# A change to a kernel

A Trainium2 kernel in raw Bass. Each change is traced through the code before it is run; then its result is given, and at the end why.

## The inputs

From the reference program:

~~~python
D_MODEL = 1024
BATCH = 1
SEQ = 128
DEPTH = 2
DEC_BATCH = 1
DEC_SEQ = 128
PAST_LEN = 128
GRID_W = 64
N_LAYERS_A = (DEPTH + 1) // 2
N_LAYERS_B = DEPTH // 2
A_HEADS = 8
A_DQK = 128
A_DV = 256
A_QK = A_HEADS * A_DQK
A_VW = A_HEADS * A_DV
A_IN_COLS = 2 * A_QK + 2 * A_VW + 4 * A_HEADS
A_CONV = 5
A_CHUNK = 64
B_CONV = 31
D_FF = 3584
N_EXPERTS = 8
TOP_K = 2
EPS = 1e-6
POS_THETA = 10000.0
kernel_name = 'hybrid_mlstm_conformer_diffusion_step'
_drawn_inputs = setup_inputs
def setup_inputs(seed: int = 0) -> dict:
    key = jax.random.key(seed)
    ks = jax.random.split(key, 32)
    nrm = lambda k, shape, s: jax.random.normal(k, shape, jnp.float32) * s
    gain = lambda k, shape: 1.0 + nrm(k, shape, 0.02)
    D = D_MODEL
    return {
        'x_prompt': nrm(ks[0], (BATCH, SEQ, D), 1.0),
        'x_sample': nrm(ks[1], (DEC_BATCH, DEC_SEQ, D), 1.0),
        'state_C': nrm(ks[2], (DEC_BATCH, N_LAYERS_A, 2, A_HEADS, A_DQK, A_DV), 0.5),
        'state_n': nrm(ks[3], (DEC_BATCH, N_LAYERS_A, 2, A_HEADS, A_DQK), 0.5),
        'state_m': nrm(ks[4], (DEC_BATCH, N_LAYERS_A, 2, A_HEADS), 1.0),
        'c': nrm(ks[5], (DEC_BATCH, D), 1.0),
        'c_ctx': nrm(ks[6], (D,), 1.0),
        'w_ada': nrm(ks[7], (DEPTH, D, 6 * D), 0.5 * D ** -0.5),
        'b_ada': nrm(ks[8], (DEPTH, 6 * D), 0.02),
        'norm_mix': gain(ks[9], (DEPTH, D)),
        'norm_ffn': gain(ks[10], (DEPTH, D)),
        'a_w_in': nrm(ks[11], (N_LAYERS_A, D, A_IN_COLS), D ** -0.5),
        'a_w_conv': nrm(ks[12], (N_LAYERS_A, A_CONV, 2 * A_QK), A_CONV ** -0.5),
        'a_b_gate': jnp.array([0.0, 3.0, 0.0, 3.0], jnp.float32)[None, :, None]
                    + nrm(ks[13], (N_LAYERS_A, 4, A_HEADS), 0.1),
        'a_gn': gain(ks[14], (N_LAYERS_A, A_VW)),
        'a_w_out': nrm(ks[15], (N_LAYERS_A, A_VW, D), A_VW ** -0.5),
        'b_w_pw1': nrm(ks[16], (N_LAYERS_B, D, 2 * D), D ** -0.5),
        'b_w_dw': nrm(ks[17], (N_LAYERS_B, B_CONV, D), B_CONV ** -0.5),
        'b_b_dw': nrm(ks[18], (N_LAYERS_B, D), 0.02),
        'b_norm': gain(ks[19], (N_LAYERS_B, D)),
        'b_w_pw2': nrm(ks[20], (N_LAYERS_B, D, D), D ** -0.5),
        'ff_w1': nrm(ks[21], (N_LAYERS_A, D, 2 * D_FF), D ** -0.5),
        'ff_w2': nrm(ks[22], (N_LAYERS_A, D_FF, D), D_FF ** -0.5),
        'moe_router': nrm(ks[23], (N_LAYERS_B, D, N_EXPERTS), D ** -0.5),
        'moe_w1': nrm(ks[24], (N_LAYERS_B, N_EXPERTS, D, 2 * D_FF), D ** -0.5),
        'moe_w2': nrm(ks[25], (N_LAYERS_B, N_EXPERTS, D_FF, D), D_FF ** -0.5),
        'norm_out': gain(ks[26], (D,)),
    }
def setup_inputs(seed=0):
    import zlib
    import numpy as np
    out = dict(_drawn_inputs(seed))
    spreads = {}
    factors = {'state_C': 4.525,
     'state_n': 8.0,
     'state_m': 6.698,
     'norm_ffn': 4.118,
     'a_gn': 6.973,
     'b_b_dw': 8.0,
     'b_norm': 6.695,
     'norm_out': 2.791}
    for name, (base, spread) in spreads.items():
        noise = np.random.default_rng([zlib.crc32(name.encode()), seed]).standard_normal(out[name].shape)
        drawn = base * np.exp(spread * noise) if base else spread * noise
        out[name] = __import__('jax').numpy.asarray(drawn.astype(out[name].dtype))
    for name, factor in factors.items():
        out[name] = (out[name] * factor).astype(out[name].dtype)
    return out
~~~

## The kernel

This version passes the check below. Parts that the changes do not touch are left out, as marked.

~~~python
import numpy as np
import concourse.bass as bass
from concourse import mybir
from contextlib import ExitStack
P = 128
D = 1024
KD = D // P
G = 2
T = G * P
HEADS = 8
DV = 256
DVA = DV + 1
DIR = 2
FF = 3584
FC = FF // P
EXPERTS = 8
# ... lines 17 to 19 left out
Q_SCALE = float(P) ** -0.5
ROWS = 32 * (DIR - 1) + HEADS
# ... lines 22 to 24 left out
MIX = 2048
ADA_TILES = 4
ADA_COLS = 512
# ... lines 28 to 43 stand in the diff
    return ST_PW1 + s + (ada_beside(s - 1) - ADA_FIRST - ADA_MID)
ST_PW2 = ST_PW1 + N_PW1 + ADA_LAST
N_PW2 = 4
# ... lines 47 to 63 left out
CUTS = len(EXPERT_ROWS) // CUT
W_BUFS = 4
FF_CUTS = 2 * FC
# ... lines 67 to 73 stand in the diff
V_GN = V_NFFN + 2 * KD
V_BDW = V_GN + 2 * KD
V_BNORM = V_BDW + KD
V_ACONV = V_BNORM + KD
V_BCONV = V_ACONV + A_TAPS * 2 * KD
V_COND = V_BCONV + B_TAPS * KD
V_ALL = V_COND + KD * G
# ... lines 81 to 88 left out
OVER = (2 * G * P - 1) // (P + 1)
ITEMS = EXPERTS + OVER
ZEROED = ITEMS + 1 + OVER
def mlstm_conformer_kernel(nc, vecs, consts, rowc, x_in, pos, w_gate, w_router, mix, ff, moe, c0, norm_out,
# ... lines 93 to 98 left out
    with ctx:
# ... lines 100 to 106 left out
        hT = sb("hT", P, KD, T)
        gate_b = sb("gate_b", P, G * D)
        so = sb("so", P, 2 * HEADS, T)
        vec = sb("vec", P, V_ALL)
# ... lines 111 to 123 left out
        small = sb("small", P, 16)
# ... lines 125 to 129 left out
        xg = nc.dram_tensor("xg", [(ITEMS + 1) * P, D], f32)
        yg = nc.dram_tensor("yg", [(ITEMS + 1) * P, D], f32)
        work = first.enter_context(nc.sbuf_tensor("work", [P, WORK], f32))
        at = [0]
        def carve(*shape, rows=P):
            n = int(np.prod(shape))
            a = work[0:rows, at[0]:at[0] + n]
            at[0] += n
            assert at[0] <= WORK
            if len(shape) == 1:
                return a
# ... lines 141 to 148 stand in the diff
        nat = carve(8, P, rows=ROWS)
        col = carve(6, ROWS)
        kscale = carve(2, ROWS)
        kw = carve(DIR, P)
        qcs = carve(DIR, DVA)
        nm = carve(DIR, DVA)
        h0 = carve(DV)
# ... lines 156 to 168 stand in the diff
        at[0] = 0
        fe = carve(2, T)
        fd = carve(T)
        pad31 = carve(KD, G, P + B_TAPS - 1)
        cv = carve(KD, T)
        odd = carve(T)
        z = carve(KD, T)
# ... lines 176 to 179 left out
        at[0] = 0
# ... lines 181 to 184 left out
        at[0] = 0
# ... lines 186 to 199 left out
        at[0] = 0
        work = hT[:, :, :].rearrange("p k t -> p (k t)")
        gain_out = work[:, 0:D]
        th = carve(ROW)
        sg = carve(ROW)
        hid_tok = carve(ROW)
        more = OVER + 1
# ... lines 207 to 213 stand in the diff
        ones = cst[:, C_ONE:C_ONE + P]
        mask = cst[:, C_MASK:C_MASK + DIR * P].rearrange("p (d t) -> p d t", d=DIR)
# ... lines 216 to 228 left out
        hT_hi = hg[:, :, :, :].rearrange("p a k t -> p (a k t)").rearrange("p (k t) -> p k t", t=T)
        hT_lo = [hid[:, 2:4, :].rearrange("p a (k t) -> p (a k) t", t=T), part("hT_lo", P, KD // 2, T)[:, :, :]]
# ... lines 231 to 236 stand in the diff
        stage_used = sem("stage_used")
        cond_exp, cond_ready, silu_zero = sem("cond_exp"), sem("cond_ready"), sem("silu_zero")
# ... lines 239 to 243 left out
        mod_ready, ada_out, ada_turned = sem("mod_ready"), sem("ada_out"), sem("ada_turned")
        gates_psum, gate_raw, gate_abs, gate_ln = sem("gates_psum"), sem("gate_raw"), sem("gate_abs"), sem("gate_ln")
        gate_M, gate_exps, nat_ready, cols_psum, cols_ready = (sem("gate_M"), sem("gate_exps"), sem("nat_ready"),
                                                               sem("cols_psum"), sem("cols_ready"))
        memsets = sem("memsets")
        proj_out, conv_done, qk_exp, qk_done, so_ready = (sem("proj_out"), sem("conv_done"), sem("qk_exp"),
                                                          sem("qk_done"), sem("so_ready"))
        front, tmp_ready, p_ready, s_ready, kw_ready = (sem("front"), sem("tmp_ready"), sem("p_ready"),
                                                        sem("s_ready"), sem("kw_ready"))
        num_done, qc_used, num_used, hn_ready = sem("num_done"), sem("qc_used"), sem("num_used"), sem("hn_ready")
        c0_in = [sem("c0_in0"), sem("c0_in1")]
        c_stored = [sem("c_stored0"), sem("c_stored1")]
# ... lines 256 to 267 left out
        zeros_ready, xg_zeroed, dest_ready, xg_stored = (sem("zeros_ready"), sem("xg_zeroed"), sem("dest_ready"),
# ... lines 269 to 276 left out
            return n % SLOTS
        def ada_stage(a):
# ... lines 279 to 289 stand in the diff
        def _(sp):
            def load(src, base, count, width, first=0):
                def one(n, row, j):
                    sp.wait_ge(stage_used, n - SLOTS + 1)
                    sp.dma_start(ring[:, slot(base + j), 0:width],
                                 src[bass.ds(row, 1), :, :].rearrange("o p n -> (o p) n")
                                 ).then_inc(loaded[slot(base + j)], 16)
# ... lines 297 to 305 left out
            sp.dma_start(vec[:, :], vecs).then_inc(vec_in, 16)
            for n in range(SLOTS):
# ... lines 308 to 311 left out
                sp.dma_start(ring[:, n, 0:MIX], mix[n]).then_inc(loaded[n], 16)
# ... lines 313 to 335 left out
        def _(pool):
            pool.memset(zeros, 0.0).then_inc(zeros_ready, 1)
            pool.memset(half[:, :], -0.5)
            pool.memset(silu_c[:, :, :], 0.0).then_inc(silu_zero, 1)
            pool.memset(vaug[:, :, :, DV:DVA], 1.0).then_inc(memsets, 1)
            pool.wait_ge(memsets, 1)
            pool.wait_ge(x_ready, 1)
# ... lines 343 to 353 stand in the diff
            def norm_root(q):
                pool.wait_ge(ss_ready, q + 1)
                pool.wait_ge(ss1_ready, q + 1)
                pool.tensor_scalar(mean[:, :], ss[:, :], EPS, None, ALU.add).then_inc(mean_ready, 1)
# ... lines 358 to 363 left out
            for it in range(ITS):
                h, g = it // 2, it % 2
                pool.wait_ge(hs_squared, it + 1)
                pool.tensor_scalar(mean[:, 0:1], small[:, 4:5], EPS, None, ALU.add).then_inc(mean_ready, 1)
                roots[0] += 1
                pool.wait_ge(mean_ready, roots[0])
                pool.tensor_tensor(small[:, 6:7], mean[:, 0:1], half[:, 0:1], ALU.pow).then_inc(hs_root, 1)
# ... lines 371 to 376 stand in the diff
            norm_root(2)
            norm_root(3)
            pool.wait_ge(xg_zeroed, 16 * ZEROED)
# ... lines 380 to 388 left out
            pool.dma_start(xi, xg[0:P, :]).then_inc(xi_in, 16)
            pool.wait_ge(plan_ready, 1)
            items = pool.value_load(plan[0:1, 0:1], min_val=EXPERTS, max_val=ITEMS)
            with pool.Fori(0, items) as i:
                pool.wait_ge(gathered, i + 1)
                pool.dma_start(xi, xg[bass.ds((i + 1) * P, P), :]).then_inc(xi_in, 16)
            pool.wait_ge(yg_stored, items * 16 + 16)
            pool.tensor_tensor(mean[:, :], half[:, :], half[:, :], ALU.add).then_inc(all_stored, 1)
# ... lines 397 to 405 left out
        def _(act):
            n_chain = [0]
            def link(ins):
                n_chain[0] += 1
                ins.then_inc(act_chain, 1)
                act.wait_ge(act_chain, n_chain[0])
# ... lines 412 to 426 left out
            def turn_out(q):
                for b in range(2):
# ... lines 429 to 431 left out
                    for i in range(4):
                        k = 4 * b + i
                        act.activation(hT[:, k, 0:P], ps[:, YB + b, i * P:(i + 1) * P], ACT.Identity,
                                       scale=scl[:, q, k, 0:1], bias=mod[:, 3 * q, k, 0:1]).then_inc(hT0_ready, 1)
            def gate_copies(q):
                for i in range(4):
# ... lines 438 to 440 left out
                    act.activation(gate[:, i // 2, (i % 2) * 512:(i % 2 + 1) * 512], ps[:, i, :],
                                   ACT.Copy).then_inc(gateb_ready, 1)
            def ada_evict(w, stage):
                act.wait_ge(stage_used, stage + 1)
                if w >= 1:
                    act.wait_ge(ada_turned, w)
                act.activation(ada_rows, ps[:, MODB, :], ACT.Copy).then_inc(ada_out, 1)
            act.wait_ge(cst_in, 16)
            square_sum(0)
            act.activation(xn[:, 0, :], x[:, 0, :], ACT.Copy, scale=rstd[:, 0:1]).then_inc(xn0_ready, 1)
# ... lines 451 to 454 left out
            for w in range(2):
                act.activation(rt[:, w, :, :], ps[0:ROWS, MISC, w * T:(w + 1) * T], ACT.Identity,
                               bias=rc[:, w:w + 1]).then_inc(gate_raw, 1)
            act.wait_ge(gate_abs, 1)
            link(act.activation(rt[:, 5, :, :], rt[:, 4, :, :], ACT.Exp))
            act.activation(rt[:, 6, :, :], rt[:, 5, :, :], ACT.Ln, bias=cst[0:ROWS, C_ONE:C_ONE + 1]).then_inc(gate_ln, 1)
            act.wait_ge(gate_M, 1)
# ... lines 462 to 492 stand in the diff
                if it == 0:
                    act.wait_ge(cols_ready, 1)
                for d in range(DIR):
                    r = 32 * d + h
# ... lines 497 to 527 stand in the diff
            def ff_high(c, j):
                n = ST_FF + c
                act.wait_ge(loaded[slot(n)], 16 * (n // SLOTS + 1))
                if c >= 2:
                    if j == 0:
                        act.wait_ge(front_used, c - 1)
                    else:
                        act.wait_ge(stage_used, ST_FF + c - 1)
# ... lines 536 to 541 stand in the diff
                ff_high(0, j)
            norm_turn(1)
            for b in range(2):
# ... lines 545 to 547 left out
                act.activation(hT_hi[:, ks, :], hT[:, ks, :], ACT.Copy).then_inc(hT_hi_ready, 1)
# ... lines 549 to 558 left out
            for s in range(N_PW1):
                act.wait_ge(stage_used, pw1_stage(s) + 1)
                act.activation(fe[:, s % 2, :], ps[:, UB + s % 2, T:2 * T], ACT.Tanh, scale=0.5).then_inc(glu_exp, 1)
# ... lines 562 to 631 left out
            for i in range(2):
                act.wait_ge(c_stored[i], 16 * (HEADS // 2))
        @block.vector
        def _(dve):
            n_chain = [0]
            def link(ins):
                n_chain[0] = n_chain[0] + 1
                ins.then_inc(dve_chain, 1)
                dve.wait_ge(dve_chain, n_chain[0])
            STT, TT, TS = dve.scalar_tensor_tensor, dve.tensor_tensor, dve.tensor_scalar
# ... lines 642 to 645 left out
            TT(silu_c[:, :, 0:G], vec[:, V_COND:V_COND + KD * G].rearrange("p (k g) -> p k g", g=G),
               ce[:, :].rearrange("p (k g) -> p k g", g=G), ALU.mult).then_inc(cond_ready, 1)
            dve.wait_ge(x_in_s, 16)
            dve.wait_ge(pos_in, 16)
            TT(x[:, 1, :], x[:, 1, :], gate[:, 1, :], ALU.add).then_inc(x_ready, 1)
# ... lines 651 to 657 stand in the diff
                         bias.unsqueeze(3).to_broadcast([P, 4, ADA_TILES, G]), ALU.add)
                v = next((v for v in (2 * w, 2 * w + 1) if v % 3 == 1), None)
                if v is None:
                    ins.then_inc(mod_ready, 1)
                else:
                    link(ins)
                    q = v // 3
                    gain = V_NMIX + (q // 2) * KD if q % 2 == 0 else V_NFFN + (q // 2) * KD
                    STT(scl[:, q, :, :], mod[:, v, :, :], 1.0, vec[:, gain:gain + KD].unsqueeze(2).to_broadcast([P, KD, G]),
                        ALU.add, ALU.mult).then_inc(mod_ready, 1)
            def square_sum(q):
                dve.tensor_tensor_reduce(out=xn[:, 1, :], in0=x[:, 1, :], in1=x[:, 1, :], scale=1.0 / D, scalar=0.0,
                                         op0=ALU.mult, op1=ALU.add, accum_out=ss[:, 1:2]).then_inc(ss1_ready, 1)
                dve.wait_ge(rstd_ready, q + 1)
            def norm(q):
                dve.wait_ge(x_ready, q + 1)
                square_sum(q)
                TS(xn[:, 1, :], x[:, 1, :], rstd[:, 1:2], None, ALU.mult).then_inc(xn1_ready, 1)
            def norm_turn(q):
                if q > 0:
                    norm(q)
                for b in range(2):
# ... lines 680 to 682 left out
                    for i in range(4):
                        k = 4 * b + i
                        TS(hT[:, k, P:T], ps[:, YB + 2 + b, i * P:(i + 1) * P], scl[:, q, k, 1:2], mod[:, 3 * q, k, 1:2],
                           ALU.mult, ALU.add).then_inc(hT1_ready, 1)
# ... lines 687 to 689 left out
            dve.wait_ge(gate_raw, 2)
# ... lines 691 to 693 left out
            STT(rt[:, 4, :, :], rt[:, 3, :, :], -1.0, rt[:, 3, :, :], ALU.mult, ALU.min).then_inc(gate_abs, 1)
# ... lines 695 to 702 left out
            link(TS(small[0:ROWS, 0:1], row[:, 6, P - 1:P], -1.0, None, ALU.mult))
            TT(rt[:, 4, :, :], rt[:, 3, :, :], row[:, 6:8, :], ALU.add).then_inc(gate_M, 1)
            dve.wait_ge(gate_M, 1)
            dve.tensor_copy(small[0:ROWS, 1:2], rt[:, 4, 0, P - 1:P]).then_inc(m_ready, 1)
            dve.wait_ge(gate_exps, 3)
# ... lines 708 to 719 stand in the diff
                    if t < A_TAPS - 1:
                        link(ins)
# ... lines 722 to 744 stand in the diff
                   ALU.add).then_inc(tmp_ready, 1)
            def out_gate(it):
                h, g = it // 2, it % 2
                dve.wait_ge(hT_back, it + 1)
                for c in range(2):
                    f = 2 * h + c
                    o = so[:, f, g * P:(g + 1) * P]
# ... lines 752 to 785 stand in the diff
                else:
                    src = nm
# ... lines 788 to 807 stand in the diff
                gv = gate_b[:, 0:G * D].rearrange("p (b n) -> p b n", b=4)
                for b in range(4):
                    ins = STT(gv[:, b, :], gv[:, b, :], scale, ps[:, YB + b, :], ALU.mult, ALU.mult)
                link(ins)
                TT(x[:, :, :], x[:, :, :], gate, ALU.add).then_inc(x_ready, 1)
# ... lines 813 to 821 left out
            for b in range(2):
                ks = slice(4 * b, 4 * b + 4)
                dve.wait_ge(hT_hi_ready, b + 1)
                TT(hT_lo[b], hT[:, ks, :], hT_hi[:, ks, :].bitcast(f32), ALU.subtract).then_inc(hT_lo_ready, 1)
# ... lines 826 to 840 left out
            for s in range(N_PW1):
# ... lines 842 to 849 left out
                for t in range(B_TAPS):
                    w = vec[:, V_BCONV + t * KD + s:V_BCONV + t * KD + s + 1]
                    src, to = pad31[:, s, :, t:t + P], even_odd[t % 2]
# ... lines 853 to 970 left out
            STT(xn[:, 1, :], x[:, 1, :], rstd[:, 1:2], no, ALU.mult, ALU.mult).then_inc(fin_ready, 1)
# ... lines 972 to 974 left out
        def _(pe):
            def arrived(n, j=None):
                j = n if j is None else j
                sl = slot(j)
                turn = n // SLOTS if isinstance(n, int) else None
                assert turn is not None
                pe.wait_ge(loaded[sl], 16 * (turn + 1))
                return ring[:, sl, :]
            def ada(a, n):
                w = arrived(n)
                k = a % KD
                if k == 0 and a >= KD:
                    pe.wait_ge(ada_out, a // KD)
                for j in range(ADA_TILES):
                    ins = pe.matmul(ps[32 * j:32 * j + 32, MODB, :], silu_c[:, k, :],
                                    w[:, j * ADA_COLS:(j + 1) * ADA_COLS], start=(k == 0), stop=(k == KD - 1))
# ... lines 991 to 1002 stand in the diff
                turned_out(q)
            def turn(q):
# ... lines 1005 to 1015 left out
            def tokens(f, k, g):
                return f[:, k, g * P:(g + 1) * P]
# ... lines 1018 to 1022 left out
            ada_turn(0)
            turned_out(0)
            pe.wait_ge(late_in, 48)
            for w in range(2):
                for k in range(KD):
# ... lines 1028 to 1106 stand in the diff
                if q == 0:
                    pe.wait_ge(mod_ready, (ADA_FIRST + ADA_MID) // KD)
                if q == 2:
                    pe.wait_ge(mod_ready, ADA_STAGES // KD)
# ... lines 1111 to 1289 left out
def kernel(**inputs):
# ... lines 1291 to 1309 left out
    def columns(w, width):
        n = w.shape[1] // width
        return w.reshape(KD, P, n, width).transpose(2, 1, 0, 3).reshape(n, P, KD * width)
    def rows_of(w, per):
        n = w.shape[0] // P // per
        return w.reshape(n, per, P, D).transpose(0, 2, 1, 3).reshape(n, P, per * D)
    ada = a["w_ada"].reshape(2, KD, P, 3, ADA_WIDE).transpose(0, 3, 1, 2, 4).reshape(ADA_STAGES, P, ADA_WIDE)
# ... lines 1317 to 1324 stand in the diff
    ff = swiglu(a["ff_w1"][0], a["ff_w2"][0])
    moe = np.empty((EXPERTS, FC, P, PER, ROW), np.float32)
    for e in range(EXPERTS):
        w1 = a["moe_w1"][0, e].reshape(KD, P, 2, GROUPS, ROW)
        w2 = a["moe_w2"][0, e].reshape(GROUPS, GC, P, 2, ROW)
        for r, (kind, q, k, half) in enumerate(EXPERT_ROWS):
# ... lines 1331 to 1350 left out
~~~

## The check

Each version is built for the chip and then run in the instruction-level simulator with its race detector on. The run must end, and the outputs must be finite and agree with the reference within bounds. A version can fail by a data race, a semaphore race, a deadlock, NaN or inf, wrong values, a read of memory that it has not written, or a refusal by the build. The simulator fills memory that was never written with NaN and refuses most reads of bytes that still belong to an earlier tile.

## Change 1, to the kernel above

~~~diff
--- before.py
+++ after.py
@@ -28,16 +28,30 @@
 ADA_WIDE = ADA_TILES * ADA_COLS
 ADA_STAGES = 2 * 6 * D // ADA_WIDE * KD
 ADA_FIRST = KD
-ST_IN = ADA_FIRST
-N_IN = 24
-ST_ADA = ST_IN + N_IN
+N_IN = 3 * HEADS
 ADA_LAST = 2 * KD
 ADA_MID = ADA_STAGES - ADA_FIRST - ADA_LAST
-ST_OUT = ST_ADA + ADA_MID
+ST_OUT = ADA_FIRST + N_IN + ADA_MID
 N_OUT = 8
 ST_FF = ST_OUT + N_OUT
 ST_PW1 = ST_FF + FC
 N_PW1 = 8
+ITS = G * HEADS
+ADA_TAIL = 5
+def ada_through(it):
+    return ADA_FIRST + min(it + 1, ITS - 2) + ADA_TAIL * max(it + 3 - ITS, 0)
+assert ada_through(ITS - 1) == ADA_FIRST + ADA_MID
+def in_beside(it):
+    h, g = it // 2, it % 2
+    if h + 1 == HEADS:
+        return []
+    return [3 * h + 4, 3 * h + 5] if g else [3 * h + 3]
+MIXER = [("in", s) for s in range(3)]
+for _it in range(ITS):
+    MIXER += [("in", s) for s in in_beside(_it)]
+    MIXER += [("ada", a) for a in range(ada_through(_it - 1), ada_through(_it))]
+IN_STAGE = [ADA_FIRST + MIXER.index(("in", s)) for s in range(N_IN)]
+ADA_AT = {a: ADA_FIRST + MIXER.index(("ada", a)) for a in range(ADA_FIRST, ADA_FIRST + ADA_MID)}
 def ada_beside(s):
     return ADA_FIRST + ADA_MID + ADA_LAST * (s + 1) // N_PW1
 def pw1_stage(s):
@@ -67,7 +81,6 @@
 FRONT = CUT * ROW // P
 def behind(row):
     return min(row // CUT + W_BUFS, CUTS)
-ITS = G * HEADS
 V_ADA = 0
 V_NMIX = V_ADA + 2 * 6 * KD
 V_NFFN = V_NMIX + 2 * KD
@@ -141,8 +154,8 @@
             names = "abcd"[:len(shape)]
             return a.rearrange(f"p ({' '.join(names)}) -> p {' '.join(names)}",
                                **{k: v for k, v in zip(names, shape)})
-        qkT = carve(2 * HEADS, T)
-        vaug = carve(G, HEADS, DVA)
+        qkT = carve(2, 2, T)
+        vaug = carve(2, G, DVA)
         c0b = carve(2, DIR, DVA)
         stc = carve(2, DIR, DVA)
         row = carve(8, P, rows=ROWS)
@@ -156,13 +169,12 @@
         hs = carve(DV)
         hn = carve(DV)
         hsq = carve(DV)
-        shared = at[0]
         tmp = carve(2, DIR, P)
         pe_ = carve(2, DIR, P)
         sT = carve(2, DIR, P)
-        at[0] = shared
         ca = carve(2, 2, T)
         eq = carve(2, 2, T)
+        zeros = carve(D)
         rt = xn[0:ROWS, :, :].rearrange("p g d -> p (g d)").rearrange("p (n g t) -> p n g t", g=G, t=P)
         ada_rows = gate_b[:, 0:ADA_COLS]
         pad = gate_b[:, ADA_COLS:ADA_COLS + 2 * 2 * G * (P + A_TAPS - 1)].rearrange("p (b j g t) -> p b j g t", b=2, j=2, g=G)
@@ -207,7 +219,6 @@
         hit = carve(more, EXPERTS)
         hit_desc = carve(more, EXPERTS)
         has, who = carve(more), carve(more)
-        zeros = qkT[:, 0:D // T, :].rearrange("p c t -> p (c t)")
         picked = ring[:, 0:2, 0:G * D].rearrange("p j (g n) -> p j g n", g=G)
         gate = gate_b[:, 0:G * D].rearrange("p (g d) -> p g d", g=G)
         ident = cst[:, C_ID:C_ID + P]
@@ -231,6 +242,7 @@
         ff_hi, ff_lo = (hid[:, _n, :].rearrange("p (c t) -> p c t", t=T) for _n in range(2))
         ps = ctx.enter_context(nc.psum_tensor("ps", [P, 8, 512], f32))
         MODB, MISC, UB, YB, QB = 0, 1, 2, 4, 6
+        ADA_AT_COL = 480
         vec_in, cst_in, x_in_s, pos_in, late_in = sem("vec_in"), sem("cst_in"), sem("x_in_s"), sem("pos_in"), sem("late_in")
         no_in = sem("no_in")
         loaded = [sem(f"loaded{i}") for i in range(SLOTS)]
@@ -279,11 +291,9 @@
             if a < ADA_FIRST:
                 return a
             if a < ADA_FIRST + ADA_MID:
-                return ST_ADA + a - ADA_FIRST
+                return ADA_AT[a]
             s = next(s for s in range(N_PW1) if a < ada_beside(s))
             return pw1_stage(s) + 1 + a - ada_beside(s - 1)
-        def ada_through(it):
-            return ADA_FIRST + ADA_MID * (it + 1) // ITS
         def wide_done(before, after):
             return [a // KD - 1 for a in range(before + 1, after + 1) if a % KD == 0]
         @block.sync
@@ -343,11 +353,6 @@
             pool.memset(pad[:, :, :, :, 0:2], 0.0).then_inc(memsets, 1)
             pool.memset(pad[:, :, :, :, P + 2:P + 4], 0.0).then_inc(memsets, 1)
             pool.wait_ge(zeros_ready, 1)
-            pool.wait_ge(loaded[0], 16)
-            for i in range(ITEMS + 1):
-                pool.dma_start(xg[i * P:(i + 1) * P, :], zeros).then_inc(xg_zeroed, 16)
-            for i in range(EXPERTS + 1, ITEMS + 1):
-                pool.dma_start(yg[i * P:(i + 1) * P, :], zeros).then_inc(xg_zeroed, 16)
             def state_in(h):
                 pool.dma_start(c0b[:, h % 2, :, :], c0[h]).then_inc(c0_in[h % 2], 16)
             roots = [0]
@@ -371,6 +376,11 @@
                 if g == 1 and h + 2 < HEADS:
                     pool.wait_ge(num_done, it + 1)
                     state_in(h + 2)
+                if it < ITEMS + 1:
+                    pool.dma_start(xg[it * P:(it + 1) * P, :], zeros).then_inc(xg_zeroed, 16)
+                elif it < ZEROED:
+                    i = it - OVER
+                    pool.dma_start(yg[i * P:(i + 1) * P, :], zeros).then_inc(xg_zeroed, 16)
             norm_root(1)
             pool.wait_ge(x_ready, 3)
             pool.memset(pad31, 0.0).then_inc(memsets, 1)
@@ -462,31 +472,29 @@
             act.activation(row[:, 2:4, :], rt[:, 4, :, :], ACT.Exp, scale=-1.0).then_inc(gate_exps, 1)
             act.activation(row[:, 4, :], row[:, 7, :], ACT.Exp, scale=-1.0, bias=rc[:, 2:3]).then_inc(gate_exps, 1)
             act.activation(row[:, 5, :], row[:, 0, :], ACT.Exp, bias=small[0:ROWS, 0:1]).then_inc(gate_exps, 1)
-            def silu_exp(s):
-                act.wait_ge(conv_done, s + 1)
-                if s >= 2:
-                    act.wait_ge(qk_done, s - 1)
-                act.activation(eq[:, s % 2, :, :], ca[:, s % 2, :, :], ACT.Tanh, scale=0.5).then_inc(qk_exp, 1)
-            for s in range(N_IN):
-                b = UB + s % 2
-                act.wait_ge(stage_used, ST_IN + s + 1)
-                if s < HEADS:
-                    if s == 0:
-                        act.wait_ge(memsets, 3)
-                    if s >= 2:
-                        act.wait_ge(conv_done, s - 1)
-                    act.activation(pad[:, s % 2, 0, :, 2:P + 2], ps[:, b, 0:T].rearrange("p (g t) -> p g t", g=G), ACT.Copy)
-                    act.activation(pad[:, s % 2, 1, :, 2:P + 2], ps[:, b, T:2 * T].rearrange("p (g t) -> p g t", g=G),
-                                   ACT.Copy).then_inc(proj_out, 1)
-                elif s < 2 * HEADS:
-                    act.activation(vaug[:, :, s - HEADS, 0:DV], ps[:, b, :].rearrange("p (g v) -> p g v", g=G),
-                                   ACT.Copy).then_inc(proj_out, 1)
-                else:
-                    i = 2 * (s - 2 * HEADS)
-                    act.activation(so[:, i:i + 2, :], ps[:, b, :].rearrange("p (c t) -> p c t", c=2), ACT.Tanh,
-                                   scale=0.5).then_inc(proj_out, 1)
-                if 1 <= s <= HEADS:
-                    silu_exp(s - 1)
+            def qk_out(h):
+                act.wait_ge(stage_used, IN_STAGE[3 * h] + 1)
+                if h == 0:
+                    act.wait_ge(memsets, 3)
+                if h >= 2:
+                    act.wait_ge(conv_done, h - 1)
+                for j in range(2):
+                    ins = act.activation(pad[:, h % 2, j, :, 2:P + 2],
+                                         ps[:, MISC, j * T:(j + 1) * T].rearrange("p (g t) -> p g t", g=G), ACT.Copy)
+                ins.then_inc(proj_out, 1)
+            def qk_tanh(h):
+                act.wait_ge(conv_done, h + 1)
+                if h >= 2:
+                    act.wait_ge(qk_done, h - 1)
+                act.activation(eq[:, h % 2, :, :], ca[:, h % 2, :, :], ACT.Tanh, scale=0.5).then_inc(qk_exp, 1)
+            def v_out(h):
+                act.wait_ge(stage_used, IN_STAGE[3 * h + 1] + 1)
+                act.activation(vaug[:, h % 2, :, 0:DV], ps[:, MISC, :].rearrange("p (g v) -> p g v", g=G), ACT.Copy
+                               ).then_inc(proj_out, 1)
+            def o_out(h):
+                act.wait_ge(stage_used, IN_STAGE[3 * h + 2] + 1)
+                act.activation(so[:, 2 * h:2 * h + 2, :], ps[:, MISC, :].rearrange("p (c t) -> p c t", c=2), ACT.Tanh,
+                               scale=0.5).then_inc(proj_out, 1)
             def decay_scores(it):
                 h, g = it // 2, it % 2
                 act.wait_ge(tmp_ready, it + 1)
@@ -497,31 +505,47 @@
                     ins = act.activation(pe_[:, it % 2, d, :], tmp[:, it % 2, d, :], ACT.Exp, scale=-1.0,
                                          bias=col[:, g, r:r + 1])
                 ins.then_inc(p_ready, 1)
-            decay_scores(0)
-            for it in range(ITS):
-                h, g = it // 2, it % 2
-                if it + 1 < ITS:
-                    decay_scores(it + 1)
-                act.wait_ge(num_done, it + 1)
-                if g == 0:
-                    if h >= 2:
-                        act.wait_ge(c_stored[h % 2], 16 * (h // 2))
-                    act.activation(stc[:, h % 2, :, :], ps[:, QB:QB + 2, 0:DVA], ACT.Copy).then_inc(qc_used, 1)
-                    act.wait_ge(qc_used, it + 1)
-                    act.dma_start(c_out[h], stc[:, h % 2, :, :]).then_inc(c_stored[h % 2], 16)
-                else:
-                    if it >= 2:
-                        act.wait_ge(num_used, it)
-                    for d in range(DIR):
-                        r = 32 * d + h
-                        ins = act.activation(qcs[:, d, :], ps[:, QB + d, 0:DVA], ACT.Copy, scale=kscale[:, 0, r:r + 1])
-                    ins.then_inc(qc_used, 1)
+            def head_squared(it):
                 act.wait_ge(num_used, it + 1)
                 act.activation(hsq, hs, ACT.Square, scale=float(DV) ** -0.5, accum_out=small[:, 4:5]
                                ).then_inc(hs_squared, 1)
                 act.wait_ge(hs_squared, it + 1)
-                for w in wide_done(ada_through(it - 1) if it else ADA_FIRST, ada_through(it)):
+            def ada_out_after(it):
+                for w in wide_done(ada_through(it - 1), ada_through(it)):
                     ada_evict(w, ada_stage(w * KD + KD - 1))
+            qk_out(0)
+            v_out(0)
+            qk_tanh(0)
+            o_out(0)
+            decay_scores(0)
+            for h in range(HEADS):
+                more_in = h + 1 < HEADS
+                it = 2 * h
+                act.wait_ge(num_done, it + 1)
+                if h >= 2:
+                    act.wait_ge(c_stored[h % 2], 16 * (h // 2))
+                act.activation(stc[:, h % 2, :, :], ps[:, QB:QB + 2, 0:DVA], ACT.Copy).then_inc(qc_used, 1)
+                act.wait_ge(qc_used, it + 1)
+                act.dma_start(c_out[h], stc[:, h % 2, :, :]).then_inc(c_stored[h % 2], 16)
+                head_squared(it)
+                decay_scores(it + 1)
+                if more_in:
+                    qk_out(h + 1)
+                ada_out_after(it)
+                it = 2 * h + 1
+                act.wait_ge(num_done, it + 1)
+                for d in range(DIR):
+                    r = 32 * d + h
+                    ins = act.activation(qcs[:, d, :], ps[:, QB + d, 0:DVA], ACT.Copy, scale=kscale[:, 0, r:r + 1])
+                ins.then_inc(qc_used, 1)
+                if more_in:
+                    qk_tanh(h + 1)
+                head_squared(it)
+                if more_in:
+                    v_out(h + 1)
+                    decay_scores(it + 1)
+                    o_out(h + 1)
+                ada_out_after(it)
             act.wait_ge(m_ready, 1)
             act.dma_start(m_out, small[0:ROWS, 1:2]).then_inc(m_stored, 16)
             gate_copies(0)
@@ -536,6 +560,7 @@
                 act.activation(w_hi[:, (2 * c + j) % W_BUFS, :], ring[:, slot(n), j * CUT * ROW:(j + 1) * CUT * ROW],
                                ACT.Copy).then_inc(hi_ready, 1)
             act.wait_ge(stage_used, ST_OUT + 1)
+            act.wait_ge(xg_zeroed, 16 * ZEROED)
             for i in range(2):
                 act.wait_ge(c_stored[i], 16 * (HEADS // 2))
             for j in range(2):
@@ -651,7 +676,7 @@
             def modulation(w):
                 dve.wait_ge(ada_turned, w + 1)
                 chunks = slice(w * 2 * KD, (w + 1) * 2 * KD)
-                src = ps[:, MISC, :].rearrange("p (c j r) -> p c j r", c=4, j=ADA_TILES)[:, :, :, 0:G]
+                src = ps[:, QB, ADA_AT_COL:512].rearrange("p (c j g) -> p c j g", c=4, j=ADA_TILES)
                 bias = vec[:, V_ADA + w * 2 * KD:V_ADA + (w + 1) * 2 * KD].rearrange("p (j c) -> p c j", c=4)
                 out = mod[:, :, :, :].rearrange("p v k g -> p (v k) g")[:, chunks, :]
                 ins = TT(out.rearrange("p (j c) g -> p c j g", c=4), src,
@@ -708,12 +733,13 @@
             dve.tensor_copy(nat[0:32, :, :], row[0:32, :, :]).then_inc(nat_ready, 1)
             dve.tensor_copy(nat[32:ROWS, :, :], row[32:ROWS, :, ::-1]).then_inc(nat_ready, 1)
             def conv_qk(s):
-                dve.wait_ge(proj_out, s + 1)
+                dve.wait_ge(proj_out, 3 * s + 1)
                 if s >= 2:
                     dve.wait_ge(qk_done, s - 1)
                 for t in range(A_TAPS):
                     for j in range(2):
-                        w = vec[:, V_ACONV + t * 2 * KD + 2 * s + j:V_ACONV + t * 2 * KD + 2 * s + j + 1]
+                        f = V_ACONV + t * 2 * KD + KD * j + s
+                        w = vec[:, f:f + 1]
                         out = ca[:, s % 2, j, :].rearrange("p (g t) -> p g t", g=G)
                         src = pad[:, s % 2, j, :, t:t + P]
                         ins = (TS(out, src, w, None, ALU.mult) if t == 0 else STT(out, src, w, out, ALU.mult, ALU.add))
@@ -722,23 +748,18 @@
                 ins.then_inc(conv_done, 1)
             def silu_qk(s):
                 dve.wait_ge(qk_exp, s + 1)
-                STT(qkT[:, 2 * s:2 * s + 2, :], eq[:, s % 2, :, :], 1.0, ca[:, s % 2, :, :], ALU.add, ALU.mult
+                STT(qkT[:, s % 2, :, :], eq[:, s % 2, :, :], 1.0, ca[:, s % 2, :, :], ALU.add, ALU.mult
                     ).then_inc(qk_done, 1)
-            dve.wait_ge(xg_zeroed, 16 * ZEROED)
-            for s in range(HEADS):
-                conv_qk(s)
-                if s >= 1:
-                    silu_qk(s - 1)
-            silu_qk(HEADS - 1)
-            dve.wait_ge(cols_psum, 1)
-            gate_cols = ps[:, MISC, 0:6 * ROWS].rearrange("p (q r) -> p q r", q=6)
-            dve.tensor_copy(col, gate_cols)
-            link(TS(kscale, gate_cols[:, 4:6, :], 0.5, None, ALU.mult))
-            TS(kscale[:, 0, :], kscale[:, 0, :], Q_SCALE, None, ALU.mult).then_inc(cols_ready, 1)
-            for s in range(2 * HEADS, N_IN):
-                i = 2 * (s - 2 * HEADS)
-                dve.wait_ge(proj_out, s + 1)
-                TS(so[:, i:i + 2, :], so[:, i:i + 2, :], 1.0, 0.5, ALU.add, ALU.mult).then_inc(so_ready, 1)
+            def gate_columns():
+                dve.wait_ge(cols_psum, 1)
+                gate_cols = ps[:, QB, 0:6 * ROWS].rearrange("p (q r) -> p q r", q=6)
+                dve.tensor_copy(col, gate_cols)
+                link(TS(kscale, gate_cols[:, 4:6, :], 0.5, None, ALU.mult))
+                TS(kscale[:, 0, :], kscale[:, 0, :], Q_SCALE, None, ALU.mult).then_inc(cols_ready, 1)
+            def o_gate(h):
+                dve.wait_ge(proj_out, 3 * h + 3)
+                TS(so[:, 2 * h:2 * h + 2, :], so[:, 2 * h:2 * h + 2, :], 1.0, 0.5, ALU.add, ALU.mult
+                   ).then_inc(so_ready, 1)
             def masked(it):
                 dve.wait_ge(front, it + 1)
                 TT(tmp[:, it % 2, :, :], ps[:, UB + it % 2, P:3 * P].rearrange("p (d t) -> p d t", d=DIR), mask,
@@ -752,34 +773,26 @@
                     ins = STT(o, ps[:, UB + it % 2, c * P:(c + 1) * P], vec[:, V_GN + f:V_GN + f + 1], o,
                               ALU.mult, ALU.mult)
                 ins.then_inc(og_ready, 1)
-            dve.wait_ge(so_ready, HEADS)
-            masked(0)
-            for it in range(ITS):
+            def weighted(it):
                 h, g = it // 2, it % 2
                 b = UB + it % 2
                 dve.wait_ge(p_ready, it + 1)
                 if it >= 2:
                     dve.wait_ge(num_done, it - 1)
-                if it == 0:
-                    dve.wait_ge(qk_done, HEADS)
                 for d in range(DIR):
                     ins = STT(sT[:, it % 2, d, :], pe_[:, it % 2, d, :], 0.25 * Q_SCALE, ps[:, b, 0:P], ALU.mult,
                               ALU.mult)
                 ins.then_inc(s_ready, 1)
-                if g == 0:
-                    if it >= 1:
-                        dve.wait_ge(num_done, it)
-                    for d in range(DIR):
-                        r = 32 * d + h
-                        ins = TS(kw[:, d, :], ps[:, b, 3 * P:4 * P], kscale[:, 1, r:r + 1], None, ALU.mult)
-                    ins.then_inc(kw_ready, 1)
+            def weighted_keys(it):
+                h = it // 2
                 if it >= 1:
-                    out_gate(it - 1)
-                if it >= 2:
-                    for w in wide_done(ada_through(it - 3) if it > 2 else ADA_FIRST, ada_through(it - 2)):
-                        modulation(w)
-                if it + 1 < ITS:
-                    masked(it + 1)
+                    dve.wait_ge(num_done, it)
+                for d in range(DIR):
+                    r = 32 * d + h
+                    ins = TS(kw[:, d, :], ps[:, UB + it % 2, 3 * P:4 * P], kscale[:, 1, r:r + 1], None, ALU.mult)
+                ins.then_inc(kw_ready, 1)
+            def head_sum(it):
+                h, g = it // 2, it % 2
                 dve.wait_ge(num_done, it + 1)
                 if g == 0:
                     src = ps[:, YB:YB + 2, :]
@@ -788,20 +801,58 @@
                     dve.wait_ge(qc_used, it + 1)
                     link(TT(nm, ps[:, YB:YB + 2, 0:DVA], qcs, ALU.add))
                 den = src[:, :, DV:DVA]
-                link(STT(small[:, 10:12].unsqueeze(2), den, -1.0, col[:, 2 + g, h:h + 33:32].unsqueeze(2), ALU.mult, ALU.max))
+                link(STT(small[:, 10:12].unsqueeze(2), den, -1.0, col[:, 2 + g, h:h + 33:32].unsqueeze(2), ALU.mult,
+                         ALU.max))
                 link(TT(small[:, 12:14].unsqueeze(2), small[:, 10:12].unsqueeze(2), den, ALU.max))
                 link(dve.reciprocal(small[:, 14:16], small[:, 12:14]))
                 link(TS(h0, src[:, 0, 0:DV], small[:, 14:15], None, ALU.mult))
                 if it >= 1:
                     dve.wait_ge(hn_ready, it)
                 STT(hs, src[:, 1, 0:DV], small[:, 15:16], h0, ALU.mult, ALU.add).then_inc(num_used, 1)
+            def head_normed(it):
                 dve.wait_ge(hs_root, it + 1)
                 if it >= 1:
                     dve.wait_ge(hT_back, it)
                 TS(hn, hs, small[:, 6:7], None, ALU.mult).then_inc(hn_ready, 1)
+            def modulations(it):
+                for w in wide_done(ada_through(it - 1), ada_through(it)):
+                    modulation(w)
+            conv_qk(0)
+            silu_qk(0)
+            gate_columns()
+            o_gate(0)
+            masked(0)
+            weighted_keys(0)
+            weighted(0)
+            for h in range(HEADS):
+                more_in = h + 1 < HEADS
+                it = 2 * h
+                if h >= 1:
+                    out_gate(it - 1)
+                head_sum(it)
+                masked(it + 1)
+                weighted(it + 1)
+                head_normed(it)
+                if more_in:
+                    conv_qk(h + 1)
+                out_gate(it)
+                if h >= 1:
+                    modulations(it - 1)
+                it = 2 * h + 1
+                if more_in:
+                    silu_qk(h + 1)
+                head_sum(it)
+                if more_in:
+                    masked(it + 1)
+                    weighted_keys(it + 1)
+                    weighted(it + 1)
+                    head_normed(it)
+                    o_gate(h + 1)
+                else:
+                    head_normed(it)
+                modulations(it - 1)
             out_gate(ITS - 1)
-            for w in wide_done(ada_through(ITS - 3), ADA_FIRST + ADA_MID):
-                modulation(w)
+            modulations(ITS - 1)
             def residual(q, last_stage, scale=1.0):
                 dve.wait_ge(stage_used, last_stage)
                 dve.wait_ge(gateb_ready, 4 * q + 4)
@@ -991,12 +1042,13 @@
                 ins.then_inc(stage_used, 1)
             def ada_turn(w):
                 pe.wait_ge(ada_out, w + 1)
-                if w == 1:
-                    pe.wait_ge(cols_ready, 1)
-                if w >= 2:
+                if w >= 1:
                     pe.wait_ge(mod_ready, w)
+                rows = ident.rearrange("p (j r) -> p j r", j=ADA_TILES)[:, :, 0:G]
                 for c in range(4):
-                    ins = pe.transpose(ps[:, MISC, c * P:(c + 1) * P], ada_rows[:, c * P:(c + 1) * P], ident)
+                    at_col = ADA_AT_COL + c * ADA_TILES * G
+                    ins = pe.matmul(ps[:, QB, at_col:at_col + ADA_TILES * G], ada_rows[:, c * P:(c + 1) * P], rows,
+                                    start=True, stop=True)
                 ins.then_inc(ada_turned, 1)
             def norm_turn(q):
                 turn(q)
@@ -1028,79 +1080,97 @@
                     ins = pe.matmul(ps[0:ROWS, MISC, w * T:(w + 1) * T], wg[:, k, w, :], hT[:, k, :],
                                     start=(k == 0), stop=(k == KD - 1))
             ins.then_inc(gates_psum, 1)
-            for s in range(N_IN):
-                n = ST_IN + s
-                w = arrived(n)
-                b = UB + s % 2
-                if s >= 2:
-                    pe.wait_ge(proj_out, s - 1)
+            def project(s):
+                w = arrived(IN_STAGE[s])
+                if s == 0:
+                    pe.wait_ge(gate_raw, 2)
+                else:
+                    pe.wait_ge(proj_out, s)
                 for j in range(2):
                     for k in range(KD):
-                        if HEADS <= s < 2 * HEADS:
-                            ins = pe.matmul(ps[:, b, j * T:(j + 1) * T], tokens(hT, k, j), w[:, k * 256:(k + 1) * 256],
+                        if s % 3 == 1:
+                            ins = pe.matmul(ps[:, MISC, j * T:(j + 1) * T], tokens(hT, k, j), w[:, k * 256:(k + 1) * 256],
                                             start=(k == 0), stop=(k == KD - 1))
                         else:
-                            ins = pe.matmul(ps[:, b, j * T:(j + 1) * T], w[:, k * 256 + j * P:k * 256 + (j + 1) * P],
+                            ins = pe.matmul(ps[:, MISC, j * T:(j + 1) * T], w[:, k * 256 + j * P:k * 256 + (j + 1) * P],
                                             hT[:, k, :], start=(k == 0), stop=(k == KD - 1))
                 ins.then_inc(stage_used, 1)
-                if s == 2 * HEADS:
-                    pe.wait_ge(nat_ready, 2)
-                    for q in range(6):
-                        ins = pe.transpose(ps[:, MISC, q * ROWS:(q + 1) * ROWS], nat[:, q, :], ident[0:ROWS, 0:ROWS])
-                    ins.then_inc(cols_psum, 1)
             def front_step(it):
                 h, g = it // 2, it % 2
                 b = UB + it % 2
+                pe.wait_ge(qk_done, h + 1)
                 if it >= 2:
                     pe.wait_ge(s_ready, it - 1)
                     pe.wait_ge(kw_ready, it // 2)
                     pe.wait_ge(og_ready, it - 1)
-                pe.matmul(ps[:, b, 0:P], tokens(qkT, HEADS + h, g), tokens(qkT, h, g), start=True, stop=True)
+                q, k = qkT[:, h % 2, 0, g * P:(g + 1) * P], qkT[:, h % 2, 1, g * P:(g + 1) * P]
+                pe.matmul(ps[:, b, 0:P], k, q, start=True, stop=True)
                 for d in range(DIR):
                     r = 32 * d + h
                     ins = pe.matmul(ps[:, b, (1 + d) * P:(2 + d) * P], ident[0:ROWS, r:r + 1].to_broadcast([ROWS, P]),
                                     nat[:, 6 + g, :], start=True, stop=True)
                 if g == 0:
-                    ins = pe.transpose(ps[:, b, 3 * P:4 * P], tokens(qkT, HEADS + h, 0), ident)
+                    ins = pe.transpose(ps[:, b, 3 * P:4 * P], k, ident)
                 ins.then_inc(front, 1)
+            def numerators(it):
+                h, g = it // 2, it % 2
+                pe.wait_ge(s_ready, it + 1)
+                if g == 0:
+                    pe.wait_ge(kw_ready, h + 1)
+                    pe.wait_ge(proj_out, 3 * h + 2)
+                else:
+                    pe.wait_ge(c0_in[h % 2], 16 * (h // 2 + 1))
+                if it == 0:
+                    pe.wait_ge(cols_ready, 1)
+                if it >= 1:
+                    pe.wait_ge(qc_used, it)
+                    pe.wait_ge(num_used, it)
+                for d in range(DIR):
+                    if g == 0:
+                        pe.matmul(ps[:, QB + d, 0:DVA], kw[:, d, :], vaug[:, h % 2, 0, :], start=True, stop=True)
+                    else:
+                        pe.matmul(ps[:, QB + d, 0:DVA], qkT[:, h % 2, 0, P:2 * P], c0b[:, h % 2, d, :], start=True,
+                                  stop=True)
+                for d in range(DIR):
+                    ins = pe.matmul(ps[:, YB + d, 0:DVA], sT[:, it % 2, d, :], vaug[:, h % 2, g, :], start=True, stop=True)
+                ins.then_inc(num_done, 1)
             def turn_head(it):
                 pe.wait_ge(hn_ready, it + 1)
                 for c in range(2):
                     ins = pe.transpose(ps[:, UB + it % 2, c * P:(c + 1) * P], hn[:, c * P:(c + 1) * P], ident)
                 ins.then_inc(hT_back, 1)
-            pe.wait_ge(qk_done, HEADS)
-            pe.wait_ge(proj_out, N_IN)
+            def ada_step(it):
+                if it >= 1:
+                    for w in wide_done(ada_through(it - 2), ada_through(it - 1)):
+                        ada_turn(w)
+                for a in range(ada_through(it - 1), ada_through(it)):
+                    ada(a, ada_stage(a))
+            for s in range(3):
+                project(s)
+            pe.wait_ge(nat_ready, 2)
+            for q in range(6):
+                ins = pe.transpose(ps[:, QB, q * ROWS:(q + 1) * ROWS], nat[:, q, :], ident[0:ROWS, 0:ROWS])
+            ins.then_inc(cols_psum, 1)
             front_step(0)
-            a = ADA_FIRST
-            for it in range(ITS):
-                h, g = it // 2, it % 2
-                pe.wait_ge(s_ready, it + 1)
-                if g == 0:
-                    pe.wait_ge(kw_ready, h + 1)
-                else:
-                    pe.wait_ge(c0_in[h % 2], 16 * (h // 2 + 1))
-                if it >= 1:
-                    pe.wait_ge(qc_used, it)
-                    pe.wait_ge(num_used, it)
-                for d in range(DIR):
-                    if g == 0:
-                        pe.matmul(ps[:, QB + d, 0:DVA], kw[:, d, :], vaug[:, 0, h, :], start=True, stop=True)
-                    else:
-                        pe.matmul(ps[:, QB + d, 0:DVA], tokens(qkT, h, 1), c0b[:, h % 2, d, :], start=True, stop=True)
-                for d in range(DIR):
-                    ins = pe.matmul(ps[:, YB + d, 0:DVA], sT[:, it % 2, d, :], vaug[:, g, h, :], start=True, stop=True)
-                ins.then_inc(num_done, 1)
-                if it + 1 < ITS:
-                    front_step(it + 1)
-                if it >= 1:
-                    for w in wide_done(ada_through(it - 2) if it > 1 else ADA_FIRST, ada_through(it - 1)):
-                        ada_turn(w)
-                while a < ada_through(it):
-                    ada(a, ada_stage(a))
-                    a += 1
+            for h in range(HEADS):
+                it = 2 * h
+                numerators(it)
+                front_step(it + 1)
+                for s in in_beside(it):
+                    project(s)
+                ada_step(it)
                 turn_head(it)
-            for w in wide_done(ada_through(ITS - 2), ADA_FIRST + ADA_MID):
+                it = 2 * h + 1
+                numerators(it)
+                for n, s in enumerate(in_beside(it)):
+                    project(s)
+                    if n == 0:
+                        front_step(it + 1)
+                ada_step(it)
+                turn_head(it)
+            for w in wide_done(ada_through(ITS - 2), ada_through(ITS - 1)):
                 ada_turn(w)
+            a = ADA_FIRST + ADA_MID
             def gate_rows(q):
                 v = 3 * q + 2
                 pe.wait_ge(mod_ready, v // 2 + 1)
@@ -1317,8 +1387,13 @@
     pw1 = a["b_w_pw1"][0]
     pw1 = np.concatenate([columns(pw1[:, :D], P), columns(pw1[:, D:], P)], axis=2)
     beside = [part for s in range(N_PW1) for part in (pw1[s:s + 1], ada[ada_beside(s - 1):ada_beside(s)])]
-    mix = np.concatenate([ada[:ADA_FIRST], columns(a["a_w_in"][0][:, :6144], 256),
-                          ada[ADA_FIRST:ADA_FIRST + ADA_MID], rows_of(a["a_w_out"][0], 2), *beside,
+    w_in = a["a_w_in"][0]
+    q, k = columns(w_in[:, :D], P), columns(w_in[:, D:2 * D], P)
+    qk = np.concatenate([m.reshape(HEADS, P, KD, P) for m in (q, k)], axis=3).reshape(HEADS, P, KD * 2 * P)
+    v, o = columns(w_in[:, 2 * D:4 * D], DV), columns(w_in[:, 4 * D:6 * D], DV)
+    into = np.stack([qk, v, o], axis=1).reshape(N_IN, P, KD * DV)
+    mixer = np.stack([into[n] if kind == "in" else ada[n] for kind, n in MIXER])
+    mix = np.concatenate([ada[:ADA_FIRST], mixer, rows_of(a["a_w_out"][0], 2), *beside,
                           rows_of(a["b_w_pw2"][0], 2)])
     def swiglu(w1, w2):
         return np.concatenate([columns(w1[:, :FF], P), columns(w1[:, FF:], P), rows_of(w2, 1)], axis=2)
~~~

### Trace

1. Diff, in order.
- Constants: `MIXER` interleaves 24 "in" stages with 24 ada stages; `ada_through` is redefined.
- `qkT` becomes [2,2,T] and `vaug` [2,G,DVA]; `ca`, `eq` no longer overlay `tmp`, `pe_`, `sT`; `zeros` gets its own D columns.
- `ADA_AT_COL = 480`: ada transposes move from bank MISC (1) to QB (6), columns 480 to 511.
- Pool: the zeroing DMAs move into the `it` loop.
- ACT, DVE, PE: projections, conv, silu and gates run per head; projections use bank MISC, gate columns use QB.
- Host: `mix` is packed in the new order.

2. Stage order. `ada_through(-1)` = 8, at it=0 9, at it=7 16, at it=13 22, at it=14 27, at it=15 32 = 8+24, which the assert requires. For it=1, MIXER holds in 4, in 5, ada 9; PE runs project(4), front_step(2), project(5), then ada_step(1). The ring order agrees. The host stacks `into[n]` as qk, v, o per head, and s%3==1 takes the token-stationary form. q is stripe 0, k is stripe 1, and the conv weight index `KD*j + s` follows.

3. Space. `qkT` falls from 4096 to 1024 columns and `vaug` from 4112 to 1028. The additions are 1024 for `zeros` and at most 2048 for separating `ca`/`eq`. The area shrinks.

4. Zeroing. OVER=511//129=3, ITEMS=11, ZEROED=15. Iterations 0 to 11 write xg; 12 to 14 write yg blocks 9 to 11. That is 15 increments of 16, matching the ACT wait and pool's later wait. `zeros` is memset and waited on `zeros_ready`. Later overlays follow ACT's `xg_zeroed` wait.

5. Deadlock in the first trips? PE project(0) needs gate_raw 2, project(1) needs proj_out 1 from qk_out(0), project(2) needs proj_out 2 from v_out(0). front_step(0) needs qk_done 1, which conv, tanh and silu supply. At it=1, numerators(1) needs s_ready 2; decay_scores(1) follows head_squared(0), which needs num_used 1 from head_sum(0). project(4) needs proj_out 4 from qk_out(1). front_step(2) needs qk_done 2 from silu_qk(1), whose tanh needs num_done 2 and conv_done 2. v_out(1) needs project(4), before front_step(2). o_out(1) needs project(5), which waits for proj_out 5 from v_out(1). No cycle. A middle trip, h=4, has the same waits and, among others, c_stored, which is already issued. At h=7 `in_beside` is empty and front_step(15) precedes the end; for it=15 the list is empty, so no front_step(16).

6. Slot reuse. v_out(h+1) overwrites the slot of head h-1 after num_done 2h+2, covering numerators(2h-1). silu_qk(h+1) follows head_sum(2h), which waited num_done 2h+1. `qcs` lost its num_used wait, but head_squared of the previous iteration waited for num_used on the same queue. These close.

7. Removed `dve.wait_ge(so_ready, HEADS)`. out_gate reads `so` that o_gate wrote on the same engine. Between them, head_sum's `link` waits on later Vector completions, and that queue is strict FIFO in the Trainium skill's PSUM page. For h=0, o_gate(0) is followed by links in head_sum(0). This is covered. proj_out 3h+3 orders ACT's write.

8. New ada_turn operands: `rows` is ident columns 32j+g, [128,4,2], eight columns; stationary is `ada_rows` 128 by 128. Output is 8 columns per c, 32 in all, 480 to 511. modulation reads c, j, g over the same span, so indices agree. Whether the builder takes the 2-D output with the 3-D moving operand is not shown.

9. Does anything live in QB columns 480 to 511 when ada_turn runs? For w=0, ada_turn(0) is called in the prologue, before turned_out(0). DVE's norm_turn reads `ps[:, YB + 2 + b, i * P:(i + 1) * P]`: YB+2 = 6 = QB. For b=0, i=3 that is bank 6, columns 384 to 511, feature block k=3 of group 1.

10. Order of writer and reader. norm_turn(q) on PE is `turn(q)` then `turned_out(q)`; for q=0 the two are split and ada_turn(0) stands directly before turned_out(0). The body of turn and lines 1018 to 1022 are left out. The gate matmuls after turned_out(0) already read hT, and the names and the split put the transposes in turn(0), ahead of ada_turn(0). The DVE evacuation uses `scl[:, 0, k, 1:2]` and `mod`, which modulation(0) produces after `ada_turned` 1. So the last 32 columns of that block are overwritten before they are read.

11. Consequence. hT[:, 3, P+96:P+128] receives scaled ada sums instead of normalized x: one feature block in eight for 32 tokens. The values are finite and the accesses are ordered through ada_turned, so neither NaN nor an address race arises. Previously the target was MISC, which the turn does not use. Nothing printed restores the columns.

12. Later ada_turns. w=1 completes at it=7, is turned in ada_step(8) and read by modulations(7) after out_gate(8). numerators(9) waits for s_ready 10, which weighted(9) gives before that modulation, so PE may write QB columns 0 to 256 while DVE reads 480 onward. Addresses differ but the bank is the same. The Trainium skill's PSUM page says same bank and quadrant collide on hardware. Likewise ada_turn(1) is not ordered after ACT's stc copy of it=8. Whether the detector works by bank is not settled here; by address nothing overlaps.

13. Gate columns in QB 0 to 239: numerators(0) waits cols_ready 1. Closed.

14. Ranking. The overwritten transpose follows on every schedule, given turn(0) ahead of ada_turn(0), and should spoil the values of the second sequence. The shared-bank accesses are a possible race and the main rival. The forecast is wrong finite values.

Verdict before the run: it gives wrong values (chance of passing: 17 in 100).

### Result

The version failed with a data race.

~~~text
PsumBankConflict: PSUM bank conflict (core 0): PE WRITE(ps) and the earlier Activation READ(ps) both use PSUM bank 6, partitions 0-31, and nothing orders them: the earlier instruction is Activation instruction #91 and engine PE is only synchronized with Activation instructions through #90.
Prior Instruction I-882 : ACT Activation wait:S[c_stored0]>=32 out=[dt.float32@work_set+3080:[[17040, 128], [1, 514]]] in=[dt.float32@ps_set+3072:[[4096, 128], [512, 2], [1, 257]], 0, 1, 0] func=ActivationFunctionType.Copy  update:S[qc_used]++1
Current Instruction I-4409 :  PE Matmult wait:S[mod_ready]>=1 out=[dt.float32@ps_set+3552:[[4096, 128], [1, 8]]] in=[dt.float32@cst_set:[[785, 128], [32, 4], [1, 2]], dt.float32@gate_b_set:[[2048, 128], [1, 128]]] start_tensor_calc=True stop_tensor_calc=True tile_size=(128, 128) tile_position=(0, 0) 
~~~

## Trying a fix

Step 12 found it: I-4409 is ada_turn(1), I-882 the stc copy of it=8, Activation #91, against PE's #90. Moving both ADA_AT_COL accesses to MISC also removes step 10's overwrite; ada_turn must then wait for proj_out, and the next project for mod_ready.

~~~diff
--- before.py
+++ after.py
@@ -677,5 +677,5 @@
                 dve.wait_ge(ada_turned, w + 1)
                 chunks = slice(w * 2 * KD, (w + 1) * 2 * KD)
-                src = ps[:, QB, ADA_AT_COL:512].rearrange("p (c j g) -> p c j g", c=4, j=ADA_TILES)
+                src = ps[:, MISC, ADA_AT_COL:512].rearrange("p (c j g) -> p c j g", c=4, j=ADA_TILES)
                 bias = vec[:, V_ADA + w * 2 * KD:V_ADA + (w + 1) * 2 * KD].rearrange("p (j c) -> p c j", c=4)
                 out = mod[:, :, :, :].rearrange("p v k g -> p (v k) g")[:, chunks, :]
@@ -1041,12 +1041,15 @@
                                     w[:, j * ADA_COLS:(j + 1) * ADA_COLS], start=(k == 0), stop=(k == KD - 1))
                 ins.then_inc(stage_used, 1)
+            n_projected, n_turned = [0], [0]
             def ada_turn(w):
+                n_turned[0] = w + 1
                 pe.wait_ge(ada_out, w + 1)
                 if w >= 1:
                     pe.wait_ge(mod_ready, w)
+                    pe.wait_ge(proj_out, n_projected[0])
                 rows = ident.rearrange("p (j r) -> p j r", j=ADA_TILES)[:, :, 0:G]
                 for c in range(4):
                     at_col = ADA_AT_COL + c * ADA_TILES * G
-                    ins = pe.matmul(ps[:, QB, at_col:at_col + ADA_TILES * G], ada_rows[:, c * P:(c + 1) * P], rows,
+                    ins = pe.matmul(ps[:, MISC, at_col:at_col + ADA_TILES * G], ada_rows[:, c * P:(c + 1) * P], rows,
                                     start=True, stop=True)
                 ins.then_inc(ada_turned, 1)
@@ -1083,4 +1086,6 @@
             def project(s):
                 w = arrived(IN_STAGE[s])
+                n_projected[0] = s + 1
+                pe.wait_ge(mod_ready, n_turned[0])
                 if s == 0:
                     pe.wait_ge(gate_raw, 2)
~~~

At it=8, ada_turn(1) waits for proj_out 16, supplied by qk_out(5) after decay_scores(9). project(16) waits for mod_ready 2; modulation(1) needs only turn_head(8) before it, so no cycle appears. ada_turn(2) and ada_turn(3) follow proj_out 24. QB keeps its own ordering, and ada_turn(0) spares the turned block. A fault in later, left-out stages could still be hidden, but MISC was their bank before the change. Chance of passing: 80 in 100.

The patched version passed the check.

The run confirms that the race is gone, deadlock-free and with correct values; it was not run on a chip. It cures the fault, giving up the transposes' move to QB and any overlap of `project(16)` with `modulation(1)`. The `mod_ready` waits at other projections repeat order already given. Whether step 10's overwrite took place rests on left-out lines 1005 to 1015 and 1018 to 1022, and it was not tested alone.

## Why change 1 failed

The rule comes from the Trainium skill's PSUM page: two engines that may access one bank and quadrant at the same time conflict whatever the columns, so columns 480 to 511 are not private to `ada_turn`. Before the change, separate banks protected these lines: ada turns used MISC, state products QB.

The outputs on a chip could be harmed too: the PSUM page measured PSUM_COLLISION and wrong read data for disjoint columns too. Whether these two would meet in time is not run.

The trace in hindsight. Step 12 reached the fault and then let it go with "Whether the detector works by bank is not settled here; by address nothing overlaps". It had just cited the page that forbids such a pair by bank and quadrant, so an unordered pair should have been ranked first, as a data race. Step 14 ranked it as merely possible. Listing PE's last ACT wait before `ada_turn(1)`, ada_out 2, against the copy's qc_used 9 would have confirmed that no wait orders the two.

Step 12's other half, DVE's `modulation` against `numerators(9)`, is sound, and the patched version parts them by bank. The overwrite in steps 9 to 11 is ordered, so it raises no race and would only show in the final comparison, which the failing run did not reach. It remains likely; in the patched version `ada_turn(0)` writes MISC. Step 8's doubt about the operand is answered: I-4409 was built and reached.

To carry over. When a change puts a small result into spare columns of a PSUM bank that is already in use, list every other engine's accesses to that bank in the same 32-partition quadrants, and for each pair find a wait, or a chain of waits, that puts one access after the other; in a loop, check the accesses before and after the new one. Disjoint columns order nothing.
